# A change to a kernel

A Trainium2 kernel in Tile. Each change is traced through the code before it is run; then its result is given, and at the end why.

## The inputs

From the reference program:

~~~python
D_MODEL = 2048
BATCH = 1
SEQ = 256
DEPTH = 1
PLE_DIM = 256
R_HEADS = 16
R_HEAD = 64
R_WIDTH = R_HEADS * R_HEAD
DECAY_LORA = 64
AAA_LORA = 64
GATE_LORA = 160
R_GN_EPS = 64e-5
RWKV_COLS = 3 * R_WIDTH + DECAY_LORA + AAA_LORA + GATE_LORA
M_HEADS = 8
M_QK = 64
M_V = 128
M_WIDTH = M_HEADS * M_V
CONV_K = 4
CHUNK = 128
M_NORM_EPS = 1e-6
MLSTM_COLS = 2 * M_HEADS * M_QK + 2 * M_WIDTH + 2 * M_HEADS
GATE_COLS = 2 * D_MODEL
IN_COLS = RWKV_COLS + MLSTM_COLS + GATE_COLS
N_GROUPS = 4
EXPERTS_PER_GROUP = 8
N_EXPERTS = N_GROUPS * EXPERTS_PER_GROUP
TOP_K = 2
D_EXPERT = 512
MOE_BLOCK = 128
LN_EPS = 1e-5
ALPHA = (2 * DEPTH) ** 0.25
BETA = (8 * DEPTH) ** -0.25
kernel_name = 'hybrid_rwkv7_mlstm_hmoe_block'
F32 = jnp.float32
~~~

The reference program's inputs, by name, type and shape:

~~~text
x: float32 [1, 256, 2048]
p: float32 [1, 1, 256, 256]
w_in: float32 [1, 2048, 10544]
mu_shift: float32 [1, 3360]
w0: float32 [1, 1024]
w_w2: float32 [1, 64, 1024]
a0: float32 [1, 1024]
w_a2: float32 [1, 64, 1024]
w_g2: float32 [1, 160, 1024]
k_k: float32 [1, 1024]
k_a: float32 [1, 1024]
r_k: float32 [1, 16, 64]
lnx_w: float32 [1, 1024]
lnx_b: float32 [1, 1024]
conv_w: float32 [1, 4, 1024]
conv_b: float32 [1, 1024]
i_bias: float32 [1, 8]
f_bias: float32 [1, 8]
mh_w: float32 [1, 1024]
b_gate: float32 [1, 4096]
w_br: float32 [1, 1024, 2048]
w_bm: float32 [1, 1024, 2048]
w_out: float32 [1, 2048, 2048]
ln1_w: float32 [1, 2048]
ln1_b: float32 [1, 2048]
w_rg: float32 [1, 2048, 4]
b_rg: float32 [1, 4]
w_re: float32 [1, 2048, 32]
b_re: float32 [1, 32]
w_gate: float32 [1, 32, 2048, 512]
w_up: float32 [1, 32, 2048, 512]
w_down: float32 [1, 32, 512, 2048]
w_pg: float32 [1, 2048, 2048]
w_ple: float32 [1, 256, 2048]
ln2_w: float32 [1, 2048]
ln2_b: float32 [1, 2048]
~~~

## The kernel

This version passes the check below. Parts that the changes do not touch are left out, as marked.

~~~python
import math
from contextlib import ExitStack, nullcontext
import numpy as np
import concourse.bass as bass
import concourse.tile as tile
from concourse import mybir
from concourse._compat import with_exitstack
FT = mybir.dt.float32
FR = mybir.dt.float32r
I32 = mybir.dt.int32
AF = mybir.ActivationFunctionType
OP = mybir.AluOpType
AX = mybir.AxisListType
ENG = mybir.EngineType
D = 2048
T = 256
NE = 32
ALPHA = 2.0 ** 0.25
CDEC = math.exp(-0.5)
_VEC = {}
_n = 0
for _name, _w in (("mu_r", 8), ("mu_k", 8), ("mu_v", 8), ("mu_l", 3), ("w0", 8), ("a0", 8), ("k_k", 8),
                  ("k_a", 8), ("r_k", 8), ("lnx_w", 8), ("lnx_b", 8), ("cw0", 8), ("cw1", 8), ("cw2", 8),
                  ("cw3", 8), ("conv_b", 8), ("mh_w", 8), ("b_gate", 32)):
    _VEC[_name] = _n
    _n += _w
NVEC = _n
_CST = {}
_n = 0
for _name, _w in (("ident", 128), ("tris", 128), ("tri", 128), ("blk", 128), ("ones", 128),
                  ("io32", 32), ("eye32", 32), ("eye64", 64), ("nm1", 64), ("nm1t", 64), ("lv", 320),
                  ("row4", 2), ("tile", 1)):
    _CST[_name] = _n
    _n += _w
NCST = _n
def _constants():
    c = np.zeros((128, NCST), np.float32)
    p = np.arange(128)[:, None]
    j = np.arange(128)[None, :]
    def put(name, a):
        c[:, _CST[name]:_CST[name] + a.shape[1]] = a
    put("ident", p == j)
    put("tri", p <= j)
    put("tris", p < j)
    put("blk", (p // 64) == (j // 64))
    put("ones", np.ones((128, 128)))
    i = p % 64
    k = np.arange(64)[None, :]
    put("eye64", i == k)
    put("nm1", -1.0 * ((i % 2 == 1) & (k == i - 1)))
    put("nm1t", -1.0 * ((k % 2 == 1) & (i == k - 1)))
    put("lv", np.concatenate([((i // b) % 2 == 1) & (k // b == i // b - 1) for b in (2, 4, 8, 16, 32)], 1))
    put("eye32", p % 32 == np.arange(32)[None, :])
    put("io32", np.broadcast_to(np.arange(32) - 1.0e4, (128, 32)))
    put("row4", 4 * (p + 128 * np.arange(2)[None, :]) - 4096)
    put("tile", p // 32 + 4096)
    return c
def _selectors():
    s = np.zeros((8, 8, 128), np.float32)
    for h in range(8):
        s[h, h, :] = 1.0
    return s.reshape(8, 1024)
PG_AT = (-1, 8, 10, 12, 14, 16, 18, 20, 22, 24)
NPG = 206
AHEAD = 4
SKIP_TO = 24
PLE_K = (6, 8, 8, 8)
LN2_POOL = (0, 2, 4, 6)
LAST_N = 2
HOOK_GU, HOOK_LN, HOOK_IT = (-10, -5, 1, 7), 12, 17
Y_M1, Y_TG = (0, 1), (0, 1)
Y_PRO = (1, 1, 1, 2, 1, 1, 2, 2, 1, 1, 1, 1, 1, 2, 1, 2)
def _carve(t, off, *dims, p0=0, p1=128):
    n = int(np.prod(dims))
    ap = t[p0:p1, off:off + n]
    if len(dims) > 1:
        names = "abcde"[:len(dims)]
        ap = ap.rearrange("p (%s) -> p %s" % (" ".join(names), " ".join(names)),
                          **{m: d for m, d in zip(names, dims)})
    return ap
@with_exitstack
def hybrid_block(ctx: ExitStack, tc: tile.TileContext, xt, xp, vec, cst, sel8, rows, ln1c, pt, w_lora, w_rkv, w_qk,
                 w_mv, w_o, w_gt, lw, lg1, w_br, w_bm, w_out, ifb, w_rt, b_rt, w_gate, w_up, w_down, w_pg, out,
                 dbg=None):
    nc = tc.nc
    pe, act, dve, pool, sp = nc.tensor, nc.scalar, nc.vector, nc.gpsimd, nc.sync
    mm = pe.matmul
    sb = ctx.enter_context(tc.tile_pool(name="sb", bufs=1))
    ps = ctx.enter_context(tc.tile_pool(name="ps", bufs=1, space=bass.MemoryType.PSUM))
    ctx.enter_context(tc.manual_schedule())
    def dump(name, ap):
        if dbg is not None and name in dbg:
            sp.dma_start(dbg[name], ap)
    def bank2():
        return ps.tile([128, 2, 512], FT, name="dps", tag="d", bufs=2)
    def bank():
        return ps.tile([128, 512], FT, name="mps", tag="m", bufs=4)
    def big(i, dt=FT):
        return sb.tile([128, 4096], dt, name=f"B{i}", tag=f"B{i}")
    B = [big(i, FR if i in (2, 7, 8, 9) else FT) for i in range(12)]
    M = sb.tile([128, 1024], FT, name="M")
    C = sb.tile([128, NCST], FT, name="C")
    V = sb.tile([128, NVEC], FT, name="V")
    V1 = sb.tile([128, 35], FT, name="V1")
    sm = sb.tile([128, 160], FT, name="sm")
    def passing(dt=FT):
        return sb.tile([128, 1280], dt, name="R", tag="R")
    R0 = passing()
    def cst_(name, w=None, o=0):
        return C[:, _CST[name] + o:_CST[name] + o + (w or 128)]
    def v_(name, i):
        return V[:, _VEC[name] + i:_VEC[name] + i + 1]
    ident = cst_("ident")
    bdmask = cst_("tris", 256).bitcast(I32)
    xh = _carve(B[8], 0, 16, 256)
    xl = _carve(B[9], 0, 16, 256)
    wraw = [_carve(B[6], 1024 * i, 2, 512) for i in range(4)]
    wh = [_carve(B[7], 512 * i, 512) for i in range(4)]
    wl = [_carve(B[7], 2048 + 512 * i, 512) for i in range(4)]
    xraw = _carve(B[3], 0, 16, 256)
    eps_r = sm[:, 0:1]
    eps_m = sm[:, 1:2]
    eps_l = sm[:, 2:3]
    one_c = sm[:, 3:4]
    dve.memset(eps_r, 64e-5)
    dve.memset(eps_m, 1e-6)
    dve.memset(eps_l, 1e-5)
    dve.memset(one_c, 1.0)
    lwt = _carve(M, 0, 512)
    lg1t = _carve(M, 512, 256, p1=32)
    zl = _carve(M, 768, 256)
    zg0 = _carve(R0, 0, 256)
    zg1 = _carve(R0, 256, 256, p1=32)
    units = []
    loads, subs, between, at_step = [], [], {}, {}
    state = {"dma": 0, "split": 0, "sub": 0, "ps": None}
    def unit(kind, srcs, nk, ncol, mv, evac):
        u = len(units)
        units.append((kind, nk, ncol, mv, evac))
        for k in range(0, nk, 2):
            loads.append([s[:, k:k + 2, :] for s in srcs])
            subs.extend([(u, k, len(loads) - 1), (u, k + 1, len(loads) - 1)])
    def issue(n):
        while state["dma"] < min(n, len(loads)):
            i = state["dma"]
            o = 0
            for s in loads[i]:
                w = s.shape[-1]
                sp.dma_start(wraw[i % 4][:, :, o:o + w], s)
                o += w
            state["dma"] += 1
            if i in between:
                between[i]()
    def split(n):
        while state["split"] < min(n, len(subs)):
            i = state["split"]
            u, k, d = subs[i]
            ncol = units[u][2]
            src, h = wraw[d % 4][:, k % 2, :ncol], wh[i % 4][:, :ncol]
            act.activation(h, src, AF.Copy)
            dve.tensor_tensor(wl[i % 4][:, :ncol], src, h.bitcast(FT), op=OP.subtract)
            if k % 2 == 1:
                issue(d + 5)
            state["split"] += 1
    mixers, evacs = [], []
    clock = {"wait": 0}
    def empty(n=1, every=False):
        while n and evacs:
            try:
                next(evacs[0])
                n -= 1
            except StopIteration:
                evacs.pop(0)
        assert n or not evacs or not every
    def advance():
        empty()
        if not mixers:
            return
        if clock["wait"] > 0:
            clock["wait"] -= 1
            return
        while mixers:
            try:
                n = next(mixers[0])
            except StopIteration:
                mixers.pop(0)
                continue
            if n:
                clock["wait"] = n - 1
                return
    def drain():
        empty(100, True)
        while mixers:
            try:
                next(mixers[0])
            except StopIteration:
                mixers.pop(0)
    def run(hi):
        i = state["sub"]
# ... lines 200 to 245 left out
    Q = _carve(F1, 1548, 2, 256)
    Kp = _carve(F1, 2060, 2, 256)
    PR = _carve(K1, 0, 2, 2, 2, 128)
# ... lines 249 to 252 left out
    QK = _carve(K1, 3072, 2, 256)
# ... lines 254 to 257 left out
    BA = _carve(K2, 0, 2, 4, 4, 128)
    TG = _carve(K0, 0, 2, 4, 2, 64)
# ... lines 260 to 267 left out
    free = {"zr": -1, "zv": -1, "Q": -1, "o": -1, "y": -1}
    def shift_mix(dst, src, mu, omu):
        act.activation(dst, src, AF.Identity, bias=0.0, scale=omu)
        dve.scalar_tensor_tensor(dst[:, 1:], src[:, :255], mu, dst[:, 1:], op0=OP.mult, op1=OP.add)
    def chunk_of(p_, c):
        return p_[:, c // 2, (c % 2) * 256:(c % 2) * 256 + 256]
    def vm(name, i):
        return v_(name, i), V1[:, _VEC[name] + i:_VEC[name] + i + 1]
    def evac_lora(p_):
        mu, omu = vm("mu_l", 0)
        shift_mix(zl, chunk_of(p_, 0), mu, omu)
        mu, omu = vm("mu_l", 1)
        shift_mix(zg0, chunk_of(p_, 1), mu, omu)
        mu, omu = vm("mu_l", 2)
        shift_mix(zg1, chunk_of(p_, 2)[:32], mu[:32], omu[:32])
        act.activation(igfg, chunk_of(p_, 2), AF.Copy)
        yield
        act.activation(zl[:64], zl[:64], AF.Tanh)
        act.activation(zg0, zg0, AF.Sigmoid)
        act.activation(zg1, zg1, AF.Sigmoid)
    def evac_rk(g):
        def f(p_):
            while free["zr"] < g - 1:
                yield
            for c in range(2):
                shift_mix(zr[:, c], chunk_of(p_, c), *vm("mu_r", 2 * g + c))
                yield
                shift_mix(zk[:, c], chunk_of(p_, 2 + c), *vm("mu_k", 2 * g + c))
                yield
            if g:
                mixers.append(rwkv(g))
        return f
    def evac_v(g):
        def f(p_):
            while free["zv"] < g - 1:
                yield
            for c in range(4):
                shift_mix(zv[:, c // 2, c % 2], chunk_of(p_, c), *vm("mu_v", 2 * g + c))
                yield
            if g == 0:
                mixers.append(rwkv(0))
        return f
    def pairs(out_, lhsT, rhs):
        for i in range(2):
            r = slice(64 * i, 64 * i + 64)
            mm(out_[r], lhsT[r], rhs[r], start=True, stop=True)
    def rwkv(g):
# ... lines 315 to 318 left out
        yield Y_PRO[0]
        pw, pa, pg = bank(), bank(), bank()
        for c in range(2):
            o = slice(c * 256, c * 256 + 256)
            w = slice(c * 128, c * 128 + 128)
            w2 = slice(256 + c * 128, 384 + c * 128)
            mm(pw[:, o], lwt[:64, w], zl[:64], start=True, stop=True)
            mm(pa[:, o], lwt[64:, w], zl[64:], start=True, stop=True)
            mm(pg[:, o], lwt[:, w2], zg0, start=True, stop=False)
            mm(pg[:, o], lg1t[:, w], zg1, start=False, stop=True)
        for c in range(2):
            act.activation(cs[:, 2 * c:2 * c + 2, 1:], pw[:, c * 256:c * 256 + 256].rearrange(
                "p (t n) -> p t n", t=2), AF.Sigmoid, bias=v_("w0", 2 * g + c))
        yield Y_PRO[1]
# ... lines 333 to 355 left out
        for c in range(2):
            act.activation(kp[:, c], aa[:, c], AF.Identity, bias=V1[:, 27 + 2 * g + c:28 + 2 * g + c],
                           scale=v_("k_a", 2 * g + c))
        yield Y_PRO[7]
# ... lines 360 to 385 left out
        for tb in range(2):
# ... lines 387 to 400 left out
        for tb in range(2):
# ... lines 402 to 425 left out
        for q in range(2):
            dve.tensor_tensor(m1f[:, q::2, :], pA[q][:, :256].rearrange("p (a n) -> p a n", n=64),
                              cst_("nm1", 64)[:, None, :].to_broadcast([128, 4, 64]), op=OP.mult)
        dve.tensor_tensor(tgf[:, :, 0, :], m1f, bc8(cst_("eye64", 64)), op=OP.add)
        for i in range(2):
            r = slice(64 * i, 64 * i + 64)
            aef = BA[r, :, :, 2, r].rearrange("p s h n -> p (s h) n")
            dve.tensor_tensor(tgf[r, :, 1, :], aef, bc8(cst_("nm1t", 64)[r]), op=OP.mult)
        dve.tensor_tensor(tgf[:, :, 1, :], tgf[:, :, 1, :], bc8(cst_("eye64", 64)), op=OP.add)
        yield 2
        for lv in range(5):
# ... lines 437 to 456 left out
        for tb in range(2):
# ... lines 458 to 465 left out
        for tb in range(2):
# ... lines 467 to 522 left out
        py = bank()
# ... lines 524 to 538 left out
    def norm(ys, tb):
        n = len(ys)
        for q, y in enumerate(ys):
            m = mean[:, tb, q::n]
            dve.tensor_reduce(m, y, axis=AX.X, op=OP.add)
            dve.tensor_scalar(m, m, -1.0 / 64, None, op0=OP.mult)
            dve.tensor_tensor(yN[:, tb, q::n], y, m[:, :, None].to_broadcast([128, 4 // n, 64]), op=OP.add)
        act.activation(ysq[:, tb], yN[:, tb], AF.Square)
        dve.tensor_reduce(rstd[:, tb], ysq[:, tb], axis=AX.X, op=OP.add)
        act.activation(rstd[:, tb], rstd[:, tb], AF.Sqrt, scale=1.0 / 64, bias=eps_r)
        dve.reciprocal(rstd[:, tb], rstd[:, tb])
        dve.tensor_tensor(yN[:, tb], yN[:, tb], rstd[:, tb, :, None].to_broadcast([128, 4, 64]), op=OP.mult)
# ... lines 551 to 578 left out
        def f(p_):
            while free["zr"] < 3:
                yield
            for c in range(4):
                src, d, i = chunk_of(p_, c), dst[:, c], 4 * w + c
                act.activation(d, src, AF.Identity, scale=v_("cw3", i), bias=v_("conv_b", i))
                for j in range(1, 4):
                    dve.scalar_tensor_tensor(d[:, j:], src[:, :256 - j], v_("cw%d" % (3 - j), i), d[:, j:],
                                             op0=OP.mult, op1=OP.add)
                yield
            act.activation(sgq, dst, AF.Sigmoid)
            dve.scalar_tensor_tensor(dst, dst, 1.0 if w == 0 else 0.125, sgq, op0=OP.mult, op1=OP.mult)
        return f
    def evac_mv(w):
        def f(p_):
            while free["Q"] < 3:
                yield
            for tb in range(2):
                act.activation(vm_[:, tb, 4 * w:4 * w + 4, :128], p_[:, tb].rearrange("p (h n) -> p h n", h=4),
                               AF.Copy)
                yield
            if w == 0:
                pool.memset(vm_[:, :, :, 128:129], 1.0)
            else:
                mixers.append(mlstm())
        return f
    def evac_o(w):
        def f(p_):
            for b in range(2):
                act.activation(so[:, 4 * w + 2 * b:4 * w + 2 * b + 2].rearrange("p c t -> p (c t)"), p_[:, b],
                               AF.Sigmoid)
                yield
            free["o"] = w
        return f
# ... lines 613 to 619 left out
        for tb in range(2):
            pe.transpose(pc[:, tb * 128:tb * 128 + 128], igfg[:, tb * 128:tb * 128 + 128], ident)
        for tb in range(2):
# ... lines 623 to 644 left out
        for tb in range(2):
# ... lines 646 to 650 left out
        for tb in range(2):
# ... lines 652 to 657 left out
        held = {}
        def scores(h):
            c, n = h // 2, slice(64 * (h % 2), 64 * (h % 2) + 64)
            e = ew[h % 2]
            p0 = bank()
            held[h] = [p0]
            mm(p0[:, 256:], sel[:, h, :], Mrow, start=True, stop=True)
            mm(p0[:, :256], kT[n, c, :128], qT[n, c, :], start=True, stop=True)
            dve.tensor_scalar(e[:, :256], p0[:, 256:], gcol[:, 0, h:h + 1], 0.0, op0=OP.add, op1=OP.min)
            dve.tensor_scalar(e[:, 256:], p0[:, 384:], gcol[:, 1, h:h + 1], 0.0, op0=OP.add, op1=OP.min)
            act.activation(e, e, AF.Exp)
        def scores_late(h):
            c, n = h // 2, slice(64 * (h % 2), 64 * (h % 2) + 64)
            held[h].append(bank())
            mm(held[h][1][:, :128], kT[n, c, 128:], qT[n, c, 128:], start=True, stop=True)
        def finish(h):
            e = ew[h % 2]
            p0, p1 = held[h]
            ed = e.rearrange("p (a b) -> p a b", b=128)
            dve.tensor_tensor(ed[:, ::2, :], ed[:, ::2, :], cst_("tri")[:, None, :].to_broadcast([128, 2, 128]),
                              op=OP.mult)
            dve.tensor_tensor(e[:, :256], e[:, :256], p0[:, :256], op=OP.mult)
            dve.tensor_tensor(e[:, 256:], e[:, 256:], p1[:, :128], op=OP.mult)
        def values(h):
            e = ew[h % 2]
            pn = held[h][1][:, 128:386]
            mm(pn[:, :129], e[:, :128], vm_[:, 0, h, :], start=True, stop=True)
            mm(pn[:, 129:], e[:, 128:256], vm_[:, 0, h, :], start=True, stop=False)
            mm(pn[:, 129:], e[:, 256:], vm_[:, 1, h, :], start=False, stop=True)
            pn2 = pn.rearrange("p (s n) -> p s n", s=2)
            dve.scalar_tensor_tensor(den[:, :, None], pn2[:, :, 128:129], -1.0, mcol[:, :, h:h + 1], op0=OP.mult,
                                     op1=OP.max)
            dve.tensor_tensor(den[:, :, None], den[:, :, None], pn2[:, :, 128:129], op=OP.max)
            dve.reciprocal(den, den)
        def copy_out(h):
            pn2 = held.pop(h)[1][:, 128:386].rearrange("p (s n) -> p s n", s=2)
            for tb in range(2):
                act.activation(hN[:, tb, h, :], pn2[:, tb, :128], AF.Copy, scale=den[:, tb:tb + 1])
        def spread(h):
            for tb in range(2):
                dve.bn_stats(hst, hN[:, tb, h, :])
                dve.bn_aggr(hmv[:, tb, h], hst)
# ... lines 700 to 745 left out
    def evac_gate(u):
        def f(p_):
            for c in range(4):
                i = 4 * u + c
                act.activation(gates[i // 16][:, i % 16], chunk_of(p_, c), AF.Sigmoid, bias=v_("b_gate", i))
                yield
        return f
    fl = lambda a: a.rearrange("p c t -> p (c t)")
    ym, mix, xa = [], [], []
    def evac_br(u):
        def f(p_):
            for b in range(2):
                gt = fl(gates[0][:, 4 * u + 2 * b:4 * u + 2 * b + 2])
                dve.tensor_tensor(gt, gt, p_[:, b], op=OP.mult)
                yield
        return f
# ... lines 762 to 778 left out
    def evac_out(u):
        def f(p_):
            x1, xres = xa
            for tb in range(2):
                o = slice(512 * u, 512 * u + 512)
                dve.scalar_tensor_tensor(x1[:, tb, o], xres[:, tb, o], ALPHA, p_[:, tb], op0=OP.mult,
                                         op1=OP.add)
                dve.bn_stats(stats[:, tb, u], x1[:, tb, o])
                yield
        return f
    wg_ = [None] * 12
    def place(i):
        if wg_[i] is None:
            wg_[i] = big(i)
        return wg_[i]
    def expert(e):
        return 8 * (e % 4) + e // 4
    QS = (2, 1, 0, 3)
    gus = [(e, q) for e in range(NE) for q in QS]
    gu_free = [0, 1, 2, 3]
    gu_at, gu_place = {}, {}
    def load_gu(n=8, x=None):
        while n and gu_free and len(gu_at) < len(gus):
            n -= 1
            e, q = gus[len(gu_at)]
            gu_place[e, q] = gu_free.pop(0)
            w = gu_at[e, q] = place(gu_place[e, q])
            for j, src in enumerate((w_gate, w_up)):
                if x is None:
                    s = src[expert(e)].rearrange("(p k) f -> p (k f)", k=16)
                else:
                    s = src[bass.ds(x, 1)].rearrange("e (p k) f -> p (e k f)", k=16)
                sp.dma_start(w[:, j * 2048:j * 2048 + 2048], s[:, q * 2048:q * 2048 + 2048])
    ring = []
    for e in range(NE):
        ring += [("pg", PG_AT.index(e - 1), 0)] if e - 1 in PG_AT else []
        ring += [("dn", e, 0), ("dn", e, 1)]
    loaded, last_place = [0], []
    def item(*key):
        if key == ("dn", NE - 1, 1):
            return place(last_place[0])
        return place((10, 5, 6, 7)[ring.index(key) % 4])
    def load_items(n, used=lambda e: nullcontext()):
        for kind, e, q in ring[loaded[0]:loaded[0] + n]:
            w = item(kind, e, q)
            if kind == "dn":
              with used(e):
                  s = w_down[expert(e)].rearrange("(c p) n -> p c n", p=128)
                  w = w.rearrange("p (c n) -> p c n", c=2)
                  for c in range(2) if e == NE - 1 else (slice(0, 2),):
                      sp.dma_start(w[:, c], s[:, 2 * q:2 * q + 2][:, c])
            else:
                sp.dma_start(w[:, :18 * NPG], w_pg[e])
        loaded[0] += n
    lnr = _carve(B[11], 0, 2, 2048)
    lnc = _carve(sm, 128, 2, 16)
    def load_lnr():
        sp.dma_start(sm[:, 128:160], ln1c)
        for i in range(2):
            sp.dma_start(lnr[:, i], rows[i:i + 1, :].to_broadcast([128, 2048]))
    xm = (xh, xl)
    def u_rk(g):
        unit("T", [w_rkv[0, g], w_rkv[1, g]], 16, 512, xm, evac_rk(g))
    def u_v(g):
        unit("T", [w_rkv[2, g], w_rkv[2, g + 1]], 16, 512, xm, evac_v(g))
    def u_gt(*us):
        for u in us:
            unit("T", [w_gt[u]], 16, 512, xm, evac_gate(u))
# ... lines 847 to 887 left out
    def vec_ready():
        pool.memset(Gf.rearrange("p a b c -> p (a b c)"), 0.0)
        dve.tensor_scalar(V1[:, :27], V[:, :27], -1.0, 1.0, op0=OP.mult, op1=OP.add)
        dve.tensor_scalar(V1[:, 27:], V[:, _VEC["k_a"]:_VEC["k_a"] + 8], -1.0, 1.0, op0=OP.mult, op1=OP.add)
    def part_x(q):
        s = slice(4 * q, 4 * q + 4)
        act.activation(xh[:, s], xraw[:, s], AF.Copy)
        dve.tensor_tensor(xl[:, s], xraw[:, s], xh[:, s].bitcast(FT), op=OP.subtract)
# ... lines 896 to 902 left out
    drain()
    rw = passing()
    wrt = _carve(rw, 0, 16, 36)
    brt = _carve(rw, 576, 36)
# ... lines 907 to 914 left out
    for tb in range(2):
# ... lines 916 to 921 left out
    for tb in range(2):
# ... lines 923 to 933 left out
    def logits(k):
        j = k % 4
        for i in range(2):
            mm(plt[32 * j:32 * j + 32, 256 * i:256 * i + 256], wrt[:, k, 4 * i:4 * i + 32], x1T[:, k, :],
               start=k < 4 and i == 0, stop=k >= 12 and i == 1)
# ... lines 939 to 954 left out
        for tb in range(2):
# ... lines 956 to 966 left out
    for tb in range(2):
# ... lines 968 to 970 left out
    for tb in range(2):
        act.activation(acc[:, tb].rearrange("t (p k) -> t k p", k=16),
                       x1[:, tb].rearrange("t (k p) -> t k p", k=16), AF.Copy, scale=ALPHA)
    def ple(u, pp=None):
        n = min(NPG, D - NPG * u)
        o = slice(NPG * u, NPG * u + n)
        w, wp = (_carve(item("pg", u, 0), *a) for a in ((0, 16, NPG), (16 * NPG, 2, NPG)))
        halves = lambda b: b.rearrange("p (s n) -> p s n", s=2)[:, :, :n]
        pd = bank2() if u else None
        pp = halves(pd[:, 0] if u else pp)
        k0 = 0
        for k1 in PLE_K * (u == 0) + (16,):
            for k in range(k0, k1):
                for tb in range(2):
                    mm(pp[:, tb], x1T[:, k, tb * 128:tb * 128 + 128], w[:, k, :n], start=k == 0 and tb == 0,
                       stop=k == 15 and tb == 1)
            k0 = k1
            if k1 < 16:
                yield
        pq = halves(pd[:, 1] if u else bank())
        for tb in range(2):
            for k in range(2):
                mm(pq[:, tb], ptT[:, k, tb * 128:tb * 128 + 128], wp[:, k, :n], start=k == 0 and tb == 0,
                   stop=k == 1 and tb == 1)
        load_items(1, used)
        sg = _carve(passing(), 0, 2, NPG)[:, :, :n]
        act.activation(sg, pp, AF.Sigmoid)
        dve.tensor_tensor(sg, sg, pq, op=OP.mult)
        dve.tensor_tensor(acc[:, :, o], acc[:, :, o], sg, op=OP.add)
    pu, pu2 = bank2(), bank2()
    ple0 = ple(0, pu2[:, 1])
    next(ple0)
    dump("x1", x1)
    ro = [768]
    def rt(*dims):
        n = int(np.prod(dims))
        a = _carve(M, ro[0], *dims)
        ro[0] += n
        return a
# ... lines 1010 to 1012 left out
    def first_max(src, n, top, sel_):
        tmp = rt(2, n)
        t1 = rt(2, 1)
        dve.tensor_reduce(top, src, axis=AX.X, op=OP.max)
        dve.tensor_tensor(tmp, src, top.to_broadcast([128, 2, n]), op=OP.is_equal)
        dve.tensor_tensor(tmp, tmp, cst_("io32", n)[:, None, :].to_broadcast([128, 2, n]), op=OP.mult)
        dve.tensor_reduce(t1, tmp, axis=AX.X, op=OP.min)
        dve.tensor_tensor(sel_, tmp, t1.to_broadcast([128, 2, n]), op=OP.is_equal)
    gmx, gsel = rt(2, 1), rt(2, 4)
# ... lines 1022 to 1025 left out
    dve.tensor_tensor(lp, lgt[:, :, 4:].rearrange("p s (g e) -> p s g e", g=4), wide(gsel), op=OP.mult)
    dve.tensor_reduce(le, lp.rearrange("p s g e -> p s e g"), axis=AX.X, op=OP.add)
    m1, s1, m2, s2 = rt(2, 1), rt(2, 8), rt(2, 1), rt(2, 8)
    first_max(le, 8, m1, s1)
# ... lines 1030 to 1034 left out
    wts, rnk = (sb.tile([128, 2, 4, 8], FT, name=n) for n in ("wts", "rnk"))
# ... lines 1036 to 1042 left out
    mm(prk[:, 64:96], cst_("ones"), fe(msel, 1), start=False, stop=True)
    next(ple0)
    eg, gw = rt(2, 4), rt(2, 1)
    dve.tensor_tensor(eg, lgt[:, :, :4], gmx.to_broadcast([128, 2, 4]), op=OP.subtract)
# ... lines 1047 to 1052 left out
    cnt = sb.tile([1, 32], I32, name="cnt")
    dve.tensor_copy(cnt, prk[0:1, 64:96])
    nxt = V[0:1, 128:160].bitcast(I32)
    def plan():
        z, a, f, x = (V[0:1, 32 * i:32 * i + 32] for i in range(4))
# ... lines 1058 to 1071 left out
    def expert_weights():
        dve.tensor_reduce(gw, eg, axis=AX.X, op=OP.add)
        dve.reciprocal(gw, gw)
        dve.tensor_scalar(w1, ee, 1.0, None, op0=OP.add)
        dve.reciprocal(w1, w1)
        dve.tensor_tensor(w1, w1, gw, op=OP.mult)
        dve.tensor_tensor(w2, w1, ee, op=OP.mult)
        dve.tensor_tensor(s1, s1, w1.to_broadcast([128, 2, 8]), op=OP.mult)
        dve.tensor_tensor(s2, s2, w2.to_broadcast([128, 2, 8]), op=OP.mult)
        dve.tensor_tensor(wt12, s1, s2, op=OP.add)
        dve.tensor_tensor(wts, tall(wt12), wide(gsel), op=OP.mult)
    xg = _carve(B[11], 0, 16, 128)
    yq = _carve(B[11], 2048, 2048)
    OH = _carve(M, 0, 2, 128)
# ... lines 1086 to 1088 left out
    rsh = sm[:, 12:14]
    wsl, wsl2 = sm[:, 14:15], V1[:, 17:18]
    xgo = [_carve(C, _CST[n], 16, 32) for n in ("eye64", "tris")]
    hbo = [_carve(sm, 32, 128), _carve(V, 0, 128)]
    def gather(oh, dst, n):
        for k0 in range(0, 16, 4):
            pf = bank().rearrange("p (k s) -> p k s", k=4)[:, :, :n]
            for k in range(4):
                kc = k0 + k
                for tb in range(2):
                    mm(pf[:, k, :], x1[:, tb, kc * 128:kc * 128 + 128], oh[:, tb, :], start=tb == 0, stop=tb == 1)
            act.activation(dst[:, k0:k0 + 4, :], pf, AF.Copy)
    def hot_quad(e0):
        dve.tensor_tensor(OH.rearrange("p s (e n) -> p s e n", e=4),
                          rnk[:, :, :, e0 // 4, None].to_broadcast([128, 2, 4, 32]),
                          cst_("io32", 32)[:, None, None, :].to_broadcast([128, 2, 4, 32]), op=OP.is_equal)
    def gather_quad(e0, lo=0):
        gather(OH[:, :, lo:], xg[:, :, lo:], 128 - lo)
        dve.tensor_tensor(OH.rearrange("p s (e n) -> p s e n", e=4), OH.rearrange("p s (e n) -> p s e n", e=4),
                          wts[:, :, :, e0 // 4, None].to_broadcast([128, 2, 4, 32]), op=OP.mult)
    def up_part(e, q, xs, pu):
        w = _carve(gu_at[e, q], 0, 2, 4, 512)
        for k in range(4):
            for j in range(4):
                mm(pu[32 * j:32 * j + 32].rearrange("p (a f) -> p a f", a=2), xs[:, 4 * q + k, :],
                   w[:, :, k, 128 * j:128 * j + 128], start=q == QS[0] and k == 0,
                   stop=q == QS[-1] and k == 3)
    def glu(pu, dst):
        act.activation(dst, pu[:, :128], AF.Sigmoid)
        dve.tensor_tensor(dst, dst, pu[:, :128], op=OP.mult)
        dve.tensor_tensor(dst, dst, pu[:, 128:256], op=OP.mult)
    def turn_h(h):
        ph = bank()
        pe.transpose(ph[:, :128], h, ident)
        act.activation(h, ph[:, :128], AF.Copy)
        return h
    def down(e, hT_, pd=None, cs=range(4)):
        pd = bank() if pd is None else pd
        for c in cs:
            w = _carve(item("dn", e, c // 2), 0, 2, 2048)
            for j in range(4):
                mm(pd[32 * j:32 * j + 32, :], hT_[:, 32 * c:32 * c + 32], w[:, c % 2, 512 * j:512 * j + 512],
                   start=c == 0, stop=c == 3)
        return pd
    def weights(sw, swt):
        pw = bank()
        for tb in range(2):
            pe.transpose(pw[:, tb * 128:tb * 128 + 128], sw[:, tb, :], ident)
        act.activation(swt, pw[:, :256], AF.Copy)
        return pw
    def scatter():
        SWT = _carve(passing(), 0, 256)
        weights(OH, SWT)
        yield
        for j in range(4):
            pt_, o = bank2(), slice(512 * j, 512 * j + 512)
            for tb in range(2):
                mm(pt_[:, tb, :], SWT[:, tb * 128:tb * 128 + 128], yq[:, o], start=True, stop=True)
            dve.tensor_tensor(acc[:, :, o], acc[:, :, o], pt_, op=OP.add)
    def hot(dst, e, base, n):
        dve.tensor_scalar(rsh, rnk[:, :, e % 4, e // 4], float(-base), None, op0=OP.add)
        for tb in range(2):
            dve.tensor_scalar(dst[:, tb, :].rearrange("p (j n) -> p j n", j=n),
                              cst_("io32", 32)[:, None, :].to_broadcast([128, n, 32]), rsh[:, tb:tb + 1], None,
                              op0=OP.is_equal)
    def pick(oh, src=None, yo=None):
        src = x1 if src is None else src
        yo = _carve(passing(), 0, 512) if yo is None else yo
        pz = bank()
        for tb in range(2):
            for j in range(4):
                mm(pz[32 * j:32 * j + 32, :], oh[:, tb, :], src[:, tb, 512 * j:512 * j + 512], start=tb == 0,
                   stop=tb == 1)
        act.activation(yo, pz, AF.Copy)
        return yo
    def turn(yo, dst):
        pz = bank()
        for i in range(4):
            pe.transpose(pz[:, 128 * i:128 * i + 128], yo[:, 128 * i:128 * i + 128], ident)
        act.activation(dst.rearrange("p (j i) s -> p i j s", i=4),
                       pz.rearrange("p (i j s) -> p i j s", i=4, s=32), AF.Copy)
    def gather_over(e, base, dst):
        hot(OHo, e, base, 1)
        turn(pick(OHo), dst)
    def hot_over(e, base, r, at=512):
        oh = _carve(r, at, 2, 128)
        hot(oh, e, base, 4)
        return oh.bitcast(FT)
    def turn_over(e, oh, ws, pw=None):
        pw = bank() if pw is None else pw
        for tb in range(2):
            pe.transpose(pw[:, tb * 128:tb * 128 + 128], oh[:, tb], ident)
        for tb in range(2):
            mm(pw[:, 256:257], oh[:, tb], wts[:, tb, e % 4, e // 4:e // 4 + 1], start=tb == 0, stop=tb == 1)
        dve.tensor_copy(ws, pw[:, 256:257])
        return pw
    def put_over(pw, r):
        act.activation(_carve(r, 1024, 256), pw[:, :256], AF.Copy)
    def weights_over(e, base, r):
        put_over(turn_over(e, hot_over(e, base, r), wsl), r)
    def scatter_over(pd, r, zs, ws=wsl):
        yh, yl, oht = _carve(r, 0, 512), _carve(r, 512, 512), _carve(r, 1024, 256)
        act.activation(yh, pd, AF.Copy, scale=ws)
        dve.scalar_tensor_tensor(yl, pd, ws, yh.bitcast(FT), op0=OP.mult, op1=OP.subtract)
        for tb in range(2):
            pz = [bank() if z is None else z for z in zs[4 * tb:4 * tb + 4]]
            for y in (yh, yl):
                for j, z in enumerate(pz):
                    q = slice(32 * j, 32 * j + 32)
                    mm(z, oht[q, tb * 128:tb * 128 + 128], y[q], start=y is yh, stop=y is yl)
            for j, z in enumerate(pz):
                o = slice(512 * j, 512 * j + 512)
                dve.tensor_tensor(acc[:, tb, o], acc[:, tb, o], z, op=OP.add)
    def block_over(e, base, h):
        r = passing(FR)
        pd = down(e, turn_h(h))
        weights_over(e, base, r)
        scatter_over(pd, r, [None] * 8)
    def rest(e, c0, base):
        if base < T:
            with tc.If(c0 > base):
                gather_over(e, base, xgo[0])
                pu = bank()
                for q in QS:
                    up_part(e, q, xgo[0], pu[:, :256])
                glu(pu, hbo[0])
                block_over(e, base, hbo[0])
                rest(e, c0, base + 32)
    def count(e, **kw):
        return nc.values_load(cnt[0:1, expert(e):expert(e) + 1], min_val=0, max_val=256,
                              skip_runtime_bounds_check_because="a count of 256 tokens", **kw)
    def used(e):
        return tc.If(count(e, engines=(ENG.SP,)) > 0)
    lr = _carve(yq, 0, 512)
    lj = _carve(yq, 512, 2, 512)
    same = _carve(yq, 1536, 128)
    oh_l = _carve(yq, 1664, 2, 128)
    ar = _carve(M, 256, 512)
    wrow, idx = V1[:, 3:4], V1[:, 4:5].bitcast(I32)
    mvj, dj, sj, mrow, rrow, stj = V1[:, 5:7], V1[:, 7:8], V1[:, 8:9], V1[:, 9:10], V1[:, 10:11], V1[:, 11:17]
    def last_ready():
        pool.memset(lr, 0.0)
        for j in range(4):
            sp.dma_start(lr[32 * j:32 * j + 2], rows[2:4, 512 * j:512 * j + 512])
        dve.tensor_copy(same.rearrange("p (j n) -> p j n", j=4),
                        cst_("eye32", 32)[:, None, :].to_broadcast([128, 4, 32]))
    def spread_rows(ln2):
        r = passing(FR)
        rh, rl, sel = _carve(r, 0, 512), _carve(r, 512, 512), _carve(r, 1024, 2, 128)
        act.activation(rh, lr, AF.Copy)
        dve.tensor_tensor(rl, lr, rh.bitcast(FT), op=OP.subtract)
        dve.tensor_copy(sel, cst_("eye32", 2)[:, :, None].to_broadcast([128, 2, 128]))
        yield
        for j in range(4):
            n = slice(32 * j, 32 * j + 2)
            for i in range(2):
                pz = bank()
                mm(pz, sel[n, i, :], rh[n], start=True, stop=False)
                mm(pz, sel[n, i, :], rl[n], start=False, stop=True)
                act.activation(ln2[:, i, 512 * j:512 * j + 512], pz, AF.Copy)
                dve.tensor_copy(lj[32 * j:32 * j + 32, i], pz[32 * j:32 * j + 32])
            yield
    def norm_all(ln2, ob):
        for tb in range(2):
            for u in range(4):
                dve.bn_stats(stats[:, tb, u], acc[:, tb, 512 * u:512 * u + 512])
            dve.bn_aggr(mv[:, tb], stats[:, tb])
            act.activation(mv[:, tb, 1:2], mv[:, tb, 1:2], AF.Sqrt, bias=eps_l)
        for tb in range(2):
            dve.reciprocal(mv[:, tb, 1:2], mv[:, tb, 1:2])
        yield
        for tb in range(2):
            for u in range(4):
                o = slice(512 * u, 512 * u + 512)
                a, z = acc[:, tb, o], ob[:, tb, o]
                dve.scalar_tensor_tensor(z, a, mv[:, tb, 0:1], ln2[:, 0, o], op0=OP.subtract, op1=OP.mult)
                if 4 * tb + u in LN2_POOL:
                    act.activation(z, z, AF.Copy, scale=mv[:, tb, 1:2])
                    pool.tensor_tensor(z, z, ln2[:, 1, o], op=OP.add)
                else:
                    dve.scalar_tensor_tensor(z, z, mv[:, tb, 1:2], ln2[:, 1, o], op0=OP.mult, op1=OP.add)
                if u == 3:
                    sp.dma_start(out[tb * 128:tb * 128 + 128, :], ob[:, tb])
                yield
    def rows_ready(base):
        hot(oh_l, NE - 1, base, 4)
        pick(oh_l[:, :, :32], acc, ar)
        pw = bank()
        for tb in range(2):
            mm(pw[:, :1], oh_l[:, tb, :], wts[:, tb, (NE - 1) % 4, (NE - 1) // 4, None], start=tb == 0, stop=tb == 1)
        for tb in range(2):
            mm(pw[:, 1:2], oh_l[:, tb, :], cst_("row4", 1, tb), start=tb == 0, stop=tb == 1)
        dve.tensor_copy(wrow, pw[:, :1])
        dve.tensor_tensor(idx, pw[:, 1:2], cst_("tile", 1), op=OP.add)
    def rows_out(pd):
        z = _carve(passing(), 0, 512)
        dve.scalar_tensor_tensor(z, pd, wrow, ar, op0=OP.mult, op1=OP.add)
        dve.bn_stats(stj, z)
        dve.bn_aggr(mvj, stj)
        pz = bank()
        mm(pz[:, :1], same, mvj[:, :1], start=True, stop=True)
        dve.scalar_tensor_tensor(dj, pz[:, :1], -0.25, mvj[:, :1], op0=OP.mult, op1=OP.add)
        dve.scalar_tensor_tensor(sj, dj, dj, mvj[:, 1:2], op0=OP.mult, op1=OP.add)
        mm(pz[:, 1:2], same, sj, start=True, stop=True)
        dve.tensor_scalar(mrow, pz[:, :1], 0.25, None, op0=OP.mult)
        act.activation(rrow, pz[:, 1:2], AF.Sqrt, scale=0.25, bias=eps_l)
        dve.scalar_tensor_tensor(z, z, mrow, lj[:, 0], op0=OP.subtract, op1=OP.mult)
        dve.reciprocal(rrow, rrow)
        dve.scalar_tensor_tensor(z, z, rrow, lj[:, 1], op0=OP.mult, op1=OP.add)
        pool.indirect_dma_start(out=out.rearrange("t (j n) -> (t j) n", j=4),
                                out_offset=bass.IndirectOffsetOnAxis(ap=idx, axis=0), in_=z, in_offset=None,
                                bounds_check=4 * T - 1, oob_is_err=False)
    hot_quad(0)
    yo = pick(OH[:, :, :32])
    c0 = count(0)
    next(ple0)
    turn(yo, xg[:, :, :32])
    next(ple0)
    expert_weights()
    plan()
    with tc.If(c0 > 32):
        gather_over(0, 32, xgo[0])
        with tc.If(c0 > 64):
            gather_over(0, 64, xgo[1])
    for e in range(NE - 1):
        i = e % 4
        with tc.If(c0 > 96):
            rest(e, c0, 96)
            gather_over(e, 32, xgo[0])
            gather_over(e, 64, xgo[1])
        sr = iter(())
        if e < NE - 2:
            hot(OHo, e + 1, 32, 1)
            hot(OHn, e + 1, 64, 1)
        else:
            ln2 = _carve(place((10, 5, 6, 7)[(len(ring) - 1) % 4]), 0, 2, 2048)
            sr = spread_rows(ln2)
        if e:
            pu, pu2 = bank2(), bank2()
        pus = [pu[:, 0, :256], pu[:, 1, :256], pu2[:, 0, :256]]
        some = lambda: tc.If(c0 > 0) if e else nullcontext()
        for q in QS:
            with some():
                up_part(e, q, xg[:, :, 32 * i:32 * i + 32], pus[0])
                if q == QS[-1]:
                    glu(pus[0], hb)
            with tc.If(c0 > 32):
                up_part(e, q, xgo[0], pus[1])
                with tc.If(c0 > 64):
                    up_part(e, q, xgo[1], pus[2])
            gu_free.append(gu_place[e, q])
            if e == 0:
                load_gu()
            next(sr, None)
        list(sr)
        if e == 0:
            list(ple0)
            gather_quad(0, 32)
        with tc.If(c0 > 32):
            glu(pus[1], hbo[0])
            with tc.If(c0 > 64):
                glu(pus[2], hbo[1])
        if e:
            v = nc.values_load(nxt[0:1, e:e + 1], min_val=0, max_val=NE, engines=(ENG.SP,),
                               skip_runtime_bounds_check_because="an expert, or 0")
            with tc.If(v > 0):
                load_gu(4, nc.s_assert_within(v - 1, 0, NE - 1, skip_runtime_bounds_check_because="v is positive"))
        if e == NE - 2:
            last_place.append(gu_free.pop())
            load_items(2, used)
        c1 = count(e + 1)
        if e < NE - 2:
            ry = passing()
            with tc.If(c1 > 32):
                yo = pick(OHo, None, _carve(ry, 0, 512))
                with tc.If(c1 > 64):
                    yo2 = pick(OHn, None, _carve(ry, 512, 512))
                    turn(yo2, xgo[1])
                turn(yo, xgo[0])
        pd = down(e, turn_h(hb))
        zs = [None, pu2[:, 0], None, None, None, None, pu2[:, 1], pu2[:, 0]]
        if e == NE - 2:
            pul, zs[1] = pu2[:, 0, :256], None
            up_part(e + 1, QS[0], xg[:, :, 96:], pul)
        if e >= NE - 4:
            r = passing(FR)
            weights_over(e, 0, r)
            if e == NE - 2:
                up_part(e + 1, QS[1], xg[:, :, 96:], pul)
            scatter_over(pd, r, [None] * 8)
        if e == NE - 2:
            up_part(e + 1, QS[2], xg[:, :, 96:], pul)
        for j in range(4 if e < NE - 4 else 0):
            src, dst = pd[32 * j:32 * j + 32, :], yq[32 * i:32 * i + 32, 512 * j:512 * j + 512]
            act.activation(dst, src, AF.Copy)
        r = passing(FR)
        oh = hot_over(e, 32, r)
        oh2 = hot_over(e, 64, r, 0)
        with tc.If(c0 > 32):
            turn_h(hbo[0])
            put_over(turn_over(e, oh, wsl), r)
            with tc.If(c0 > 64):
                turn_over(e, oh2, wsl2, pu[:, 1])
                down(e, turn_h(hbo[1]), pu[:, 0])
            down(e, hbo[0], pu2[:, 1])
        if e < NE - 3:
            load_items(2, used)
        with tc.If(c0 > 32):
            scatter_over(pu2[:, 1], r, zs)
            with tc.If(c0 > 64):
                put_over(pu[:, 1], r)
                scatter_over(pu[:, 0], r, [None] * 8, wsl2)
        c0 = c1
        if i == 3:
            sc = scatter()
            next(sc)
            hot_quad(e + 1)
            gather_quad(e + 1)
            list(sc)
        if e == NE - 4:
            last_ready()
            rows_ready(0)
        if e in PG_AT:
            list(ple(PG_AT.index(e)))
            if e == PG_AT[-1]:
                gu_free.append(4)
    e = NE - 1
    ob = _carve(item("dn", NE - 2, 0), 0, 2, 2048)
    na = norm_all(ln2, ob)
    next(na)
    pd = bank()
    up_part(e, QS[3], xg[:, :, 96:], pul)
    for _ in range(LAST_N):
        next(na)
    glu(pul, hb)
    hT = turn_h(hb)
    act.activation(sm[:, 15:16], one_c, AF.Sqrt)
    list(na)
    down(e, hT, pd)
    rows_out(pd)
    def rest_last(base):
        if base < T:
            with tc.If(c0 > base):
                gather_over(e, base, xgo[0])
                pu = bank()
                for q in QS:
                    up_part(e, q, xgo[0], pu[:, :256])
                glu(pu, hbo[0])
                rows_ready(base)
                rows_out(down(e, turn_h(hbo[0])))
                rest_last(base + 32)
    rest_last(32)
def _layout(i):
    f = lambda n: np.asarray(i[n])[0]
    A = np.ascontiguousarray
    perm = (16 * np.arange(128)[None, :] + np.arange(16)[:, None]).reshape(-1)
    kp = lambda w, n: A(w.reshape(n, 128, w.shape[1]).transpose(1, 0, 2))
    tiles = lambda w, c: A(np.stack([kp(w[:, o:o + c], w.shape[0] // 128) for o in range(0, w.shape[1], c)]))
    x, p, w_in = np.asarray(i["x"])[0], f("p"), f("w_in")
    a = {}
    a["xt"] = kp(x.T, 16)
    a["xp"] = A(x[:, perm])
    cols = {"mu_l": np.zeros(384, np.float32)}
    mu = f("mu_shift")
    cols["mu_r"], cols["mu_k"], cols["mu_v"] = mu[:1024], mu[1024:2048], mu[2048:3072]
    cols["mu_l"][:288] = mu[3072:]
    for n in ("w0", "a0", "k_k", "k_a", "lnx_w", "lnx_b", "conv_b", "mh_w", "b_gate"):
        cols[n] = f(n)
    cols["r_k"] = f("r_k").reshape(-1)
    for j in range(4):
        cols["cw%d" % j] = f("conv_w")[j]
    vec = np.zeros((128, NVEC), np.float32)
    for n, v in cols.items():
        vec[:, _VEC[n]:_VEC[n] + v.size // 128] = v.reshape(-1, 128).T
    a["vec"] = vec
    a["cst"] = _constants()
    a["sel8"] = _selectors()
    a["ln1c"] = A(np.concatenate([f("ln1_w").reshape(128, 16), f("ln1_b").reshape(128, 16)], 1))
    a["rows"] = A(np.stack([f("ln1_w")[perm], f("ln1_b")[perm], f("ln2_w"), f("ln2_b")]))
    a["pt"] = kp(p.T, 2)
    lora = np.zeros((D, 384), np.float32)
    lora[:, :288] = w_in[:, 3072:3360]
    lora[:, 288:296] = w_in[:, 5408:5416]
    lora[:, 320:328] = w_in[:, 5416:5424]
    a["w_lora"] = kp(lora, 16)
    a["w_rkv"] = A(tiles(w_in[:, :3072], 256).reshape(3, 4, 128, 16, 256))
    a["w_qk"] = tiles(w_in[:, 3360:4384], 512)
    a["w_mv"] = tiles(w_in[:, 4384:5408], 512)
    a["w_o"] = tiles(w_in[:, 5424:6448], 512)
    a["w_gt"] = tiles(w_in[:, 6448:], 512)
    low = np.concatenate([np.concatenate([f("w_w2"), f("w_a2")], 0).reshape(128, 4, 256),
                          f("w_g2")[:128].reshape(128, 4, 256)], 2)
    a["lw"] = A(low.transpose(1, 0, 2))
    a["lg1"] = A(f("w_g2")[128:].reshape(32, 4, 256).transpose(1, 0, 2))
    a["w_br"] = tiles(f("w_br"), 512)
    a["w_bm"] = tiles(f("w_bm"), 512)
    a["w_out"] = tiles(f("w_out")[:, perm], 512)
    a["ifb"] = A(np.concatenate([f("i_bias"), f("f_bias")])[None])
    a["w_rt"] = A(np.concatenate([f("w_rg"), f("w_re")], 1).reshape(128, 16, 36))
    a["b_rt"] = A(np.concatenate([f("b_rg"), f("b_re")])[None])
    for n in ("w_gate", "w_up", "w_down"):
        a[n] = A(f(n))
    n = -(-D // NPG)
    wpg, wpl = np.zeros((128, 16, n * NPG), np.float32), np.zeros((128, 2, n * NPG), np.float32)
    wpg[:, :, :D], wpl[:, :, :D] = f("w_pg").reshape(128, 16, D), kp(f("w_ple"), 2)
    cut = lambda w, m: w.reshape(128, m, n, NPG).transpose(2, 0, 1, 3).reshape(n, 128, m * NPG)
    a["w_pg"] = A(np.concatenate([cut(wpg, 16), cut(wpl, 2)], 2))
    return a
_INS = ["xt", "xp", "vec", "cst", "sel8", "rows", "ln1c", "pt", "w_lora", "w_rkv", "w_qk", "w_mv", "w_o", "w_gt", "lw",
        "lg1", "w_br", "w_bm", "w_out", "ifb", "w_rt", "b_rt", "w_gate", "w_up", "w_down", "w_pg"]
_OUTS = [((256, 2048), "float32")]
def kernel(**inputs):
    import numpy as _np
    import concourse.bacc as _bacc
    import concourse.tile as _tile
    from concourse import mybir as _mybir
    from concourse.bass_utils import run_bass_kernel_spmd as _run
    nc = _bacc.Bacc("TRN2", target_bir_lowering=False, num_devices=1)
    laid = _layout(inputs)
    arrays, args = {}, []
    for name in _INS:
        a = laid[name]
        arrays[f"in_{name}_dram"] = a
        args.append(nc.dram_tensor(f"in_{name}_dram", a.shape, _mybir.dt.from_np(a.dtype), kind="ExternalInput").ap())
    for i, (shape, dtype) in enumerate(_OUTS):
        dt = _mybir.dt.from_np(_np.dtype(dtype))
        args.append(nc.dram_tensor(f"out_{i}_dram", shape, dt, kind="ExternalOutput").ap())
    with _tile.TileContext(nc) as tc:
        hybrid_block(tc, *args)
    r = _run(nc, [arrays], core_ids=[0])
    got = tuple(r.results[0][f"out_{i}_dram"] for i in range(len(_OUTS)))
    return got[0].reshape(1, 256, 2048)
~~~

## The check

Each version is built for the chip and then run in the instruction-level simulator with its race detector on. The run must end, and the outputs must be finite and agree with the reference within bounds. A version can fail by a data race, a semaphore race, a deadlock, NaN or inf, wrong values, a read of memory that it has not written, or a refusal by the build. The simulator fills memory that was never written with NaN and refuses most reads of bytes that still belong to an earlier tile. Tile gives a tile its slot at its first write; tiles of one tag take their slots in the order in which the code first writes them, while other ready work may be reordered; a deadlock over slots is found when the kernel is built.

## Change 1, to the kernel above

~~~diff
--- before.py
+++ after.py
@@ -66,7 +66,7 @@
 SKIP_TO = 24
 PLE_K = (6, 8, 8, 8)
 LN2_POOL = (0, 2, 4, 6)
-LAST_N = 2
+LAST_N = (2, 2, 2)
 HOOK_GU, HOOK_LN, HOOK_IT = (-10, -5, 1, 7), 12, 17
 Y_M1, Y_TG = (0, 1), (0, 1)
 Y_PRO = (1, 1, 1, 2, 1, 1, 2, 2, 1, 1, 1, 1, 1, 2, 1, 2)
@@ -1224,7 +1224,7 @@
     same = _carve(yq, 1536, 128)
     oh_l = _carve(yq, 1664, 2, 128)
     ar = _carve(M, 256, 512)
-    wrow, idx = V1[:, 3:4], V1[:, 4:5].bitcast(I32)
+    at_rows = {NE - 2: (V1[:, 18:19], V1[:, 19:20].bitcast(I32)), NE - 1: (V1[:, 3:4], V1[:, 4:5].bitcast(I32))}
     mvj, dj, sj, mrow, rrow, stj = V1[:, 5:7], V1[:, 7:8], V1[:, 8:9], V1[:, 9:10], V1[:, 10:11], V1[:, 11:17]
     def last_ready():
         pool.memset(lr, 0.0)
@@ -1270,34 +1270,41 @@
                 if u == 3:
                     sp.dma_start(out[tb * 128:tb * 128 + 128, :], ob[:, tb])
                 yield
-    def rows_ready(base):
-        hot(oh_l, NE - 1, base, 4)
+    def rows_ready(e, base):
+        w, idx = at_rows[e]
+        hot(oh_l, e, base, 4)
         pick(oh_l[:, :, :32], acc, ar)
         pw = bank()
         for tb in range(2):
-            mm(pw[:, :1], oh_l[:, tb, :], wts[:, tb, (NE - 1) % 4, (NE - 1) // 4, None], start=tb == 0, stop=tb == 1)
+            mm(pw[:, :1], oh_l[:, tb, :], wts[:, tb, e % 4, e // 4, None], start=tb == 0, stop=tb == 1)
         for tb in range(2):
             mm(pw[:, 1:2], oh_l[:, tb, :], cst_("row4", 1, tb), start=tb == 0, stop=tb == 1)
-        dve.tensor_copy(wrow, pw[:, :1])
+        dve.tensor_copy(w, pw[:, :1])
         dve.tensor_tensor(idx, pw[:, 1:2], cst_("tile", 1), op=OP.add)
-    def rows_out(pd):
-        z = _carve(passing(), 0, 512)
-        dve.scalar_tensor_tensor(z, pd, wrow, ar, op0=OP.mult, op1=OP.add)
+    def rows_norm(e, pd, z):
+        dve.scalar_tensor_tensor(z, pd, at_rows[e][0], ar, op0=OP.mult, op1=OP.add)
         dve.bn_stats(stj, z)
         dve.bn_aggr(mvj, stj)
+        yield
         pz = bank()
         mm(pz[:, :1], same, mvj[:, :1], start=True, stop=True)
         dve.scalar_tensor_tensor(dj, pz[:, :1], -0.25, mvj[:, :1], op0=OP.mult, op1=OP.add)
         dve.scalar_tensor_tensor(sj, dj, dj, mvj[:, 1:2], op0=OP.mult, op1=OP.add)
+        yield
         mm(pz[:, 1:2], same, sj, start=True, stop=True)
         dve.tensor_scalar(mrow, pz[:, :1], 0.25, None, op0=OP.mult)
         act.activation(rrow, pz[:, 1:2], AF.Sqrt, scale=0.25, bias=eps_l)
         dve.scalar_tensor_tensor(z, z, mrow, lj[:, 0], op0=OP.subtract, op1=OP.mult)
         dve.reciprocal(rrow, rrow)
         dve.scalar_tensor_tensor(z, z, rrow, lj[:, 1], op0=OP.mult, op1=OP.add)
+    def rows_put(e, z):
         pool.indirect_dma_start(out=out.rearrange("t (j n) -> (t j) n", j=4),
-                                out_offset=bass.IndirectOffsetOnAxis(ap=idx, axis=0), in_=z, in_offset=None,
+                                out_offset=bass.IndirectOffsetOnAxis(ap=at_rows[e][1], axis=0), in_=z, in_offset=None,
                                 bounds_check=4 * T - 1, oob_is_err=False)
+    def rows_out(e, pd):
+        z = _carve(passing(), 0, 512)
+        list(rows_norm(e, pd, z))
+        rows_put(e, z)
     hot_quad(0)
     yo = pick(OH[:, :, :32])
     c0 = count(0)
@@ -1368,16 +1375,16 @@
         pd = down(e, turn_h(hb))
         zs = [None, pu2[:, 0], None, None, None, None, pu2[:, 1], pu2[:, 0]]
         if e == NE - 2:
-            pul, zs[1] = pu2[:, 0, :256], None
+            pul, zs = pu2[:, 0, :256], [None] * 8
+            z0 = _carve(C, _CST["eye64"], 512)
+            rn = rows_norm(e, pd, z0)
+            next(rn)
             up_part(e + 1, QS[0], xg[:, :, 96:], pul)
-        if e >= NE - 4:
+            next(rn)
+        elif e >= NE - 4:
             r = passing(FR)
             weights_over(e, 0, r)
-            if e == NE - 2:
-                up_part(e + 1, QS[1], xg[:, :, 96:], pul)
             scatter_over(pd, r, [None] * 8)
-        if e == NE - 2:
-            up_part(e + 1, QS[2], xg[:, :, 96:], pul)
         for j in range(4 if e < NE - 4 else 0):
             src, dst = pd[32 * j:32 * j + 32, :], yq[32 * i:32 * i + 32, 512 * j:512 * j + 512]
             act.activation(dst, src, AF.Copy)
@@ -1407,25 +1414,27 @@
             list(sc)
         if e == NE - 4:
             last_ready()
-            rows_ready(0)
+            rows_ready(NE - 2, 0)
         if e in PG_AT:
             list(ple(PG_AT.index(e)))
             if e == PG_AT[-1]:
                 gu_free.append(4)
+    list(rn)
     e = NE - 1
+    rows_ready(e, 0)
     ob = _carve(item("dn", NE - 2, 0), 0, 2, 2048)
     na = norm_all(ln2, ob)
     next(na)
-    pd = bank()
-    up_part(e, QS[3], xg[:, :, 96:], pul)
-    for _ in range(LAST_N):
-        next(na)
+    for q in range(1, 4):
+        up_part(e, QS[q], xg[:, :, 96:], pul)
+        for _ in range(LAST_N[q - 1]):
+            next(na)
     glu(pul, hb)
     hT = turn_h(hb)
     act.activation(sm[:, 15:16], one_c, AF.Sqrt)
     list(na)
-    down(e, hT, pd)
-    rows_out(pd)
+    rows_put(NE - 2, z0)
+    rows_out(e, down(e, hT))
     def rest_last(base):
         if base < T:
             with tc.If(c0 > base):
@@ -1434,8 +1443,8 @@
                 for q in QS:
                     up_part(e, q, xgo[0], pu[:, :256])
                 glu(pu, hbo[0])
-                rows_ready(base)
-                rows_out(down(e, turn_h(hbo[0])))
+                rows_ready(e, base)
+                rows_out(e, down(e, turn_h(hbo[0])))
                 rest_last(base + 32)
     rest_last(32)
 def _layout(i):
~~~

### Trace

1. The diff in order.
   - `LAST_N` becomes a tuple of three counts.
   - `wrow, idx` become `at_rows`, adding V1[:,18:19] and V1[:,19:20] for expert 30.
   - `rows_ready` takes `e`; it touches `oh_l`, `ar`, wts and two "m" banks, one in `pick` and one for `pw`.
   - `rows_out` is split into generator `rows_norm` (a `pz` bank, stj, mvj, dj, sj, mrow, rrow), `rows_put` (the scatter to `out`) and a wrapper.
   - At e=30: `zs = [None] * 8`, `z0` in C at eye64, `rn` advanced twice, one `up_part`; the scatter of expert 30's first 32 tokens goes.
   - At e=28 `rows_ready(NE - 2, 0)`.
   - After the loop: `list(rn)`, `rows_ready(31, 0)`, three `up_part` calls interleaved with `na`, `rows_put(30, z0)`, `rows_out(31, ...)`.
   - `rest_last` passes `e`.

2. `LAST_N`: `norm_all` yields once after the statistics and eight times after. One `next`, then 2+2+2, leaves two for `list(na)`. No StopIteration.

3. V1 is [128, 35]. Printed late users: 3..16 and `wsl2` at 17. Columns 18 and 19 are written by `rows_ready(30,0)` at e=28. They are read at e=30 (weight) and in `rows_put` (index). Nothing printed overwrites them between, and they are distinct from columns 3 and 4, so `rows_ready(31,0)` does not spoil expert 30's index before its put.

4. Is `ar` for expert 30 complete when picked at e=28? `expert(e)` is 8*(e%4)+e//4, so e=30 lies in group 2 and e=28, 29, 31 in groups 0, 1, 3. The weights carry `wide(gsel)`, one group per token. Experts 26 and earlier of group 2 were scattered by e=27 at the latest, and the last `ple` ran at e=24. Only expert 30 is missing from those rows, and `rows_norm` adds it. Tokens 32 and up of expert 30 are other tokens and still go through `scatter_over`. Values agree.

5. `ar` for expert 31 is now picked after `list(rn)`. The reader for expert 30, the first instruction of `rows_norm`, was emitted at e=30. Acc rows of group 3 received only zeros since e=28. `norm_all` reads acc and writes `ob`, not acc. Order is closed by tracked dependences on `ar` and `oh_l`.

6. Does `z0` overwrite live data? `_CST["eye64"]` spans 64+64+64+320 = 512 columns, exactly `xgo[0]`. row4 and tile lie after it. At e=30 `xgo[0]` is last read by `up_part(e, q, xgo[0], pus[1])` and the reload is guarded by `if e < NE - 2`. The next writer is `rest_last`, after `rows_put`. `turn_h(hbo[0])` uses sm[32:160]. No clash; the mask columns of the mixers are dead by then.

7. `pul = pu2[:, 0, :256]` must survive from the first `up_part` at e=30 to `glu(pul, hb)`. With `zs = [None] * 8` no scatter writes pu2[:,0]; the overflow down uses pu2[:,1] and the second overflow uses pu. After the loop no `bank2()` is made. All four q parts run once: QS[0] at e=30, QS[1..3] later, start at QS[0], stop at QS[3]. Groups sit in one quadrant each. Correct.

8. Empty slots: one-hot columns are zero, so the index is 0 + p//32 + 4096, beyond `bounds_check` 1023, and the put skips it. Writes to `out` come in the order row DMAs, put of 30, put of 31, all on the same tensor with tracked overlap; the groups are disjoint too. Scratch dj, sj, mvj of expert 30 finishes at `list(rn)`, before `rows_out(31)`.

9. How long does `pz` of `rows_norm(30)` live? The second `next(rn)` runs `pz = bank()` and `mm(pz[:, :1], same, ...)`, so it takes one of the four "m" slots. The generator then yields. Its last users are `mm(pz[:, 1:2], same, sj, ...)`, the `mrow` read and the Sqrt, all emitted by `list(rn)` after the loop. The slot cannot be released before those. Three "m" slots remain for everything between.

10. What uses "m" between? At e=30, inside `with tc.If(c0 > 32)`: `turn_h(hbo[0])` one bank, `turn_over` one, perhaps `turn_h(hbo[1])` one; each finishes after its copy, so three slots serve. The downs use pu and pu2. Then the second If: `scatter_over(pu2[:, 1], r, zs)` with eight Nones. For tb=0, `pz = [bank() ... for z in zs[0:4]]` gives z0..z3. The loop is `for y in (yh, yl)` outside and `for j, z` inside. So the matmuls come as yh z0, yh z1, yh z2, yh z3, then yl z0..z3, then the four DVE adds.

11. Run the slots: held pz = slot A; z0, z1, z2 = B, C, D. The first write of z3 needs a fifth slot. A waits for `list(rn)`, emitted after the If and outside it, and an If block is scheduled as one unit. B waits for the yl matmul of z0 and its add, both emitted after the yh matmul of z3. In code order on the PE that is a cycle. The If body is built whatever c0 is, so data do not help.

12. Could reordering save it? The yl matmul of z0 does not depend on z3; if the scheduler moved it and the add ahead, B would free. But the kernel runs under `tc.manual_schedule()`, and its interleaved generators only make sense if code order is kept. On that reading z3 stays blocked. The Trainium skill does not say how the slot chooser behaves here, so some doubt remains.

13. Compare with the former version: at e=30 `zs` also had four Nones for tb=0, but no "m" tile was held across; `pd` was read before z0..z3 and the old `rows_out` ran `pz` from start to end in one piece. So four of four fitted. Under `c0 > 64`, `scatter_over(pu[:, 0], r, [None] * 8, wsl2)` now meets the same shortage.

14. Weighing: indices, values and aliases hold on the printed lines. The one fault is a PSUM bank held across a four-bank scatter with four slots, to be found as a slot deadlock at the build, before any simulation. The remaining chance of a pass rests on reordering within the If block.

Verdict before the run: it deadlocks (chance of passing: 27 in 100).

### Result

The version deadlocked.

~~~text
DeadlockException: Deadlock detected!
Tile mps_48762 (needed by I-48759, BassTileConditionalBlock from kernel.py::1403) is waiting for a slot of tag 'm' of pool 'ps' (bufs=4); only 1 of that tag's slots is held (by mps_48696), but this control-flow block can't start until as many are free as its body uses.
If the tiles on a line above must be live at the same time, raise bufs= for their tag or give some of them another tag.
  line 1525, in kernel: with _tile.TileContext(nc) as tc:
~~~

## Trying a fix

Steps 9 to 11 found it: `mps_48696` is the `pz` of `rows_norm` for expert 30, one of four "m" slots, and the block at line 1403 is the second `tc.If(c0 > 32)`, needing all four. The generator must finish before that block.

~~~diff
--- before.py
+++ after.py
@@ -1401,4 +1401,6 @@
         if e < NE - 3:
             load_items(2, used)
+        elif e == NE - 2:
+            list(rn)
         with tc.If(c0 > 32):
             scatter_over(pu2[:, 1], r, zs)
@@ -1420,5 +1422,4 @@
             if e == PG_AT[-1]:
                 gu_free.append(4)
-    list(rn)
     e = NE - 1
     rows_ready(e, 0)
~~~

The last reads of `pz` now precede the four-bank scatter, so all four slots can come free. The first overflow block still runs with one slot held, but its body makes only three banks. `lj` is ready from `spread_rows`, and `z0` stays untouched until its put. The remaining risk is a later fault that the build failure hid, such as a clash over V1 columns 18 and 19 in left-out lines, which looks small. Chance of passing: 85 in 100.

The patched version passed the check.

The run confirms that finishing `pz` before the second `tc.If(c0 > 32)` clears the deadlock, and the outputs agree; the patched version was not run on a chip. The patch cures the fault for the check. It gives up spreading the end of `rows_norm` past the overflow scatter and the loop's end, while the three-part split of `norm_all` stays. Both hunks only move one `list(rn)`, so they were tested together. No other printed place needs mending.

## Why change 1 failed

The rule that decides the case comes from the message: a control-flow block cannot start until as many slots of a tag are free as its body uses, where the body makes all its tiles of that tag itself. Where code order is kept, as under `tc.manual_schedule()` here, a slot of such a tag whose last users are emitted behind such a block is therefore lost to that block, and where fewer slots are left than its body uses, the two wait for each other. The old `rows_out` ran `pz` from start to end in one piece, after the loop, so the four-bank scatter found no slot held across it.

On a chip. The build stops while the instructions are being ordered, so no program exists and nothing reaches a chip.

The trace in hindsight. The forecast was right, and for the real cause. Steps 9 to 11 decided it. Step 11 is false in one detail: "z0, z1, z2 = B, C, D". The block takes no slot at all; the message counts one held, and the block waits at its start. That settles the doubt of step 12: reordering inside the body cannot help a block that never starts. Step 10's count of three for the earlier If agrees with the message, which names the later block, and with the patched version, which passes with `pz` still held across the earlier one. Recounted and found right: the 512 columns of step 6, the yields of step 2 and the four Nones of step 13. The trace named no second fault, and the passing run showed none.

To carry over. When a helper becomes a generator that yields while holding a pool tile, count the slots it keeps until its last user, and compare what is left with the slots of that tag that any `tc.If` body emitted in between uses for tiles made inside it, since the block starts only with as many free.
